# A change to a kernel

A Trainium2 kernel in raw Bass. Each change is traced through the code before it is run; then its result is given, and at the end why.

## The inputs

From the reference program:

~~~python
D_MODEL = 1024
BATCH = 1
SEQ = 256
DEPTH = 2
DEC_BATCH = 8
DEC_SEQ = 4
PAST_LEN = 2048
PAGE_SIZE = 128
GLA_HEADS = 4
GLA_DK = 64
GLA_DV = 128
GLA_RANK = 16
GLA_TAU = 16.0
GLA_CHUNK = 64
GMLP_GROUPS = 4
GMLP_WIDTH = 512
GMLP_CHUNK = 128
CONV_WIDTH = 512
CONV_K = 31
SWA_HEADS = 8
SWA_KV_HEADS = 2
SWA_GROUP = SWA_HEADS // SWA_KV_HEADS
SWA_HEAD_DIM = 64
WINDOW = 128
ROPE_DIM = SWA_HEAD_DIM // 4
ROPE_THETA = 500000.0
N_BRANCH = 4
BRANCH_WIDTH = 512
FFN_HIDDEN = ((8 * D_MODEL // 3 + 255) // 256) * 256
IN_SPLITS = (GLA_HEADS * GLA_DK, GLA_HEADS * GLA_DK, GLA_HEADS * GLA_DV, GLA_HEADS * GLA_DV, GLA_RANK,
             GMLP_WIDTH, GMLP_WIDTH, CONV_WIDTH, CONV_WIDTH,
             SWA_HEADS * SWA_HEAD_DIM, SWA_KV_HEADS * SWA_HEAD_DIM, SWA_KV_HEADS * SWA_HEAD_DIM)
IN_COLS = sum(IN_SPLITS)
NORM_EPS = 1e-6
LN_EPS = 1e-5
kernel_name = "hybrid_gla_gmlp_conv_swa_step"
~~~

The reference program's inputs, by name, type and shape:

~~~text
x_prompt: float32 [1, 256, 1024]
x_sample: float32 [8, 4, 1024]
state_gla: float32 [2, 8, 4, 64, 128]
state_conv: float32 [2, 8, 30, 512]
cache_swa_k: float32 [2, 8, 128, 2, 64]
cache_swa_v: float32 [2, 8, 128, 2, 64]
norm1_g: float32 [2, 1024]
w_in: float32 [2, 1024, 4368]
b_in: float32 [2, 4368]
w_alpha2: float32 [2, 16, 256]
b_alpha: float32 [2, 256]
gla_norm_g: float32 [2, 128]
gmlp_ln_g: float32 [2, 512]
gmlp_ln_b: float32 [2, 512]
w_spatial: float32 [2, 4, 128, 128]
b_spatial: float32 [2, 4, 128]
conv_w: float32 [2, 31, 512]
conv_b: float32 [2, 512]
conv_ln_g: float32 [2, 512]
conv_ln_b: float32 [2, 512]
q_norm_g: float32 [2, 64]
k_norm_g: float32 [2, 64]
sinks: float32 [2, 8]
w_gate: float32 [2, 1024, 4096]
b_gate: float32 [2, 4096]
w_branch: float32 [2, 4, 512, 1024]
w_out: float32 [2, 1024, 1024]
norm2_g: float32 [2, 1024]
w_gate_up: float32 [2, 1024, 5632]
w_down: float32 [2, 2816, 1024]
~~~

## The kernel

This version passes the check below. Parts that the changes do not touch are left out, as marked.

~~~python
import math
from contextlib import ExitStack
import concourse.bass as bass
import numpy as np
from concourse import mybir
DEPTH, D_MODEL, SEQ, DEC_B, DEC_T, PAST = 2, 1024, 256, 8, 4, 2048
WIN, HD, CONV_K, CONV_W = 128, 64, 31, 512
FFN = 2816
IN_COLS = 4368
P = 128
TS = DEC_B * DEC_T
T = SEQ + TS
KC = D_MODEL // P
HC = FFN // P
NSEG = SEQ // 64
HIST = CONV_K - 1
EXT = DEC_T + HIST
NEG = -1.0e30
C_A, C_G, D_Q, D_K, D_V, A_Q, A_K, A_V, A_R, B_U, B_V = 0, 4, 8, 12, 13, 14, 16, 18, 22, 26, 30
NZ = 34
RING = 4
UNIT = P
SLOT = KC * UNIT
DOWN_UNITS = (6, 8, 8)
# ... lines 25 to 30 left out
BLOCKS = DN0 + 3 * KC
TZ, TG = 0, NZ
TB = TG + 4 * KC
TO = TB + 4 * KC
TU = TO + KC
TD = TU + 2 * HC
TILES = TD + KC
C_TILES = 8
LO_ON_VECTOR = ((0, 1, 2, 3, 4, 5, 10), (0, 1, 2, 10))
LO_SWITCH = BR0 + RING
def lo_on_vector(g):
    l, b = divmod(g, BLOCKS)
    return b >= LO_SWITCH or b in LO_ON_VECTOR[l]
LO_AT = []
for _g in range(DEPTH * BLOCKS):
    LO_AT.append(1 + sum(1 for _h in range(_g) if lo_on_vector(_h) == lo_on_vector(_g)))
PER_BANK = [TB // 2 + (TILES - TB) // 4] * 2 + [(TILES - TB) // 4] * 2
assert TB % 2 == 0 and (TILES - TB) % 4 == 0 and (TU - TB) % 4 == 0
_cols, PARAM_AT = 0, {}
for _name, _n in (("b_in", NZ), ("b_gate", 4 * KC), ("norm1", KC), ("norm2", KC), ("b_alpha", 2), ("gla_g", 1),
                  ("gmlp_g", 4), ("gmlp_b", 4), ("conv_w", 4 * CONV_K), ("conv_b", 4), ("conv_g", 4),
                  ("conv_lb", 4), ("q_g", 1), ("k_g", 1), ("sink", 18), ("b_lr", 1)):
    PARAM_AT[_name] = _cols
    _cols += _n
PARAMS = _cols
CONST_AT, _cols = {}, 0
for _name, _n in (("ones", P), ("eps6", 1), ("eps5", 1), ("heads", P), ("ident", P), ("upper", P), ("band", 2 * P),
                  ("new", 2 * (P + TS)), ("seg", T), ("cos", T), ("sin", T),
                  ("gla", 64), ("gla_s", TS), ("of_b", 4 * DEC_B), ("of_4", 2), ("rep", TS), ("spread", P)):
    CONST_AT[_name] = _cols
    _cols += _n
CONSTS = _cols
STEP = dict(
    chunk1=44, chunk2=45, chunk3=46, gla_spread=53, n1_sums=0, n1_rstd=0, n1_sums0=3, n1_rstd0=3, c_gate0=12,
    lr_sums=8, c_gate=8, qk_sq=14, qk_sums=14, qk_rstd=3, qk_turned=20, scores0=25, tok_copied=27, scores1=9,
    exp0=20, exp1=25, probs_turned=21, probs_copied=31, prompt_pv=26, prompt_od=25, smp_scores=27, conv0=35,
    conv1=48, exp_s=33, probs_s_turned=35, probs_s_copied=32, smp_pv=26, smp_od=36, decay_in=24, decay_log=22,
    v_copied=40, decay_exp=35, att_in=41, k_copied=43, gelu=46, chunks=43, smp_old=33, old_out=44, smp_out=47,
# ... lines 69 to 72 left out
CONV_RUNS = (8, 1, 0, 2, 5, 2, 0, 2, 4, 1, 12, 3, 4, 3, 1, 4, 6, 5, 2, 4, 9, 10, 8, 9, 10, 7, 3, 8, 2, 0, 3, 5,
             2, 0, 5, 1, 0, 11, 2, 4, 2, 3, 6, 5, 0, 6, 7, 4, 13, 0, 11, 13, 7, 3)
STORES_PER_LAYER = 9
ORDER = (0, 3, 2, 1)
FIRST = SLOT // 2
UNSCALED = 5
X_SPLIT = KC - 1
FIRST_CONSTS = CONST_AT["heads"]
WARM_UP = 27
CONSTS_AT = 6
GLA_BANKS = (2, 3, 6, 7)
TURN = [(p + 8) % 16 if p < 16 else p for p in range(32)]
BRANCH_IN = ((A_R, "a_out"), (D_Q, "prompt_od"), (C_A, "c_out"), (B_U, "b_out"))
SPLIT_STEPS = {"in1": 1, "in2": 2, "in3": 3}
def bank_of(t):
    return t % 2 if t < TB else (t - TB) % 4
def turn_of(t):
    return t // 2 if t < TB else (t - TB) // 4 + (TB // 2 if bank_of(t) < 2 else 0)
def trunk_program(nc, dram):
    f32, f32r = mybir.dt.float32, mybir.dt.float32r
    ACT, ALU, AX = mybir.ActivationFunctionType, mybir.AluOpType, mybir.AxisListType
    ctx = ExitStack()
    with ctx:
        def sb(name, cols, dt=f32):
            return ctx.enter_context(nc.sbuf_tensor(name, [P, *cols], dt))
        def sem(name):
            return ctx.enter_context(nc.semaphore(name))
# ... lines 100 to 113 left out
        work = sb("work", [6144])
# ... lines 115 to 124 left out
        qz = sb("qz", [4, T])
# ... lines 126 to 131 left out
        rs_m = sb("rs_m", [T])
        q_smp = sb("q_smp", [DEC_B, TS])
        state = sb("state", [2, P])
        ps = ctx.enter_context(nc.psum_tensor("ps", [P, 8, 512], f32))
        def p(name, i=0, n=1):
            at = PARAM_AT[name] + i
            return prm[:, at:at + n]
        def c(name, n=None, i=0):
            at = CONST_AT[name] + i
            return cst[:, at:at + (n or P)]
        added = work[:, 5760:5760 + T]
        sq = work[:, 0:KC * T].rearrange("p (c t) -> p c t", t=T)
        sq5 = work[:, 0:5 * T].rearrange("p (c t) -> p c t", t=T)
        r5 = work[:, 5 * T:10 * T].rearrange("p (c t) -> p c t", t=T)
# ... lines 146 to 156 left out
        bcum, e_pos, k_neg, e_last = gl[:, 0], gl[:, 1], gl[:, 2], gl[:, 3]
        v_tok = zg[:, C_G:C_G + 4, :].rearrange("p a t -> p (a t)")[:, 0:1024]\
            .rearrange("p (a n) -> p a n", a=2)
        v_tok_s = work[:, 2304:2816]
        k_tok = work[:, 2816:3328].rearrange("p (a n) -> p a n", a=2)
        k_tok_s = work[:, 3328:3584]
        att_s = work[:, 3584:3712].rearrange("p (h i) -> p h i", h=4)
        k_own = work[:, 3712:4224].rearrange("p (i n) -> p i n", i=2)
        q_own = work[:, 1152:1152 + 2 * DEC_B * TS].rearrange("p (k b n) -> p k b n", k=2, b=DEC_B)
        old_out = work[:, 2048:2304]
        gla_o = z[:, A_Q:A_Q + 4, :]
        c_sq = z[:, C_G:C_G + 4, :]
# ... lines 169 to 176 left out
        def taps_of(k):
            a = hist_s[:, k, :, 0:DEC_T]
            return bass.AP(tensor=a.tensor, offset=a.offset, ap=[*a.ap, [1, CONV_K]])
# ... lines 180 to 202 left out
        def E(name):
            if name not in ev:
                ev[name] = sem(name)
            return ev[name]
        def steps_of(place):
            def at(step):
                while place[0] < STEP[step]:
                    yield
            return at
        def branch_part(k):
            if k < 4:
                return a_hi[:, k, :], a_lo[:, k, :]
            return x_hi[:, k_slot(KC + k), :], x_lo[:, k_slot(KC + k), :]
        block = ctx.enter_context(nc.Block())
        def slot_free(eng, g):
            if g >= RING:
                eng.wait_ge(blocks_done, g - RING + 1)
        def wait_block(eng, l, b):
            eng.wait_ge(blocks_done, l * BLOCKS + b + 1)
        def wait_lo(eng, g):
            eng.wait_ge(lo_dve if lo_on_vector(g) else lo_pool, LO_AT[g])
        def wait_drained(eng, l, t):
            eng.wait_ge(bank_free[bank_of(t)], l * PER_BANK[bank_of(t)] + turn_of(t) + 1)
        def bank_wait(eng, l, t):
            before = l * PER_BANK[bank_of(t)] + turn_of(t)
            if before:
                eng.wait_ge(bank_free[bank_of(t)], before)
        XN, BR, MG, N2, NX = 0, KC, 3 * KC, 4 * KC, 5 * KC
        def x_part_at(l, k):
            return X_SPLIT + l * (6 * KC) + (k + 1)
        def x_piece(i):
            return dram["x"].rearrange("p (h c t) -> p h c t", h=4, t=T)[:, i]
        @block.sync
        def _(sp):
            def row(name, i):
                return dram[name][i:i + 1].rearrange("a p n -> (a p) n")
            def load(src, g, units):
                slot = g % RING
                if g >= RING:
                    wait_lo(sp, g - RING)
                sp.dma_start(raw[:, slot, 0:units * UNIT], src).then_inc(raw_in[slot], 16)
            def params(l):
                sp.dma_start(prm[:, :], row("params", l)).then_inc(prm_in, 16)
            def params0(at, to):
                sp.dma_start(prm[:, at:to], row("params", 0)[:, at:to])\
                    .then_inc(raw0_in if at == norm1 else prm_in, 16)
            def small_loads(l, i):
                if i == 0:
# ... lines 251 to 273 left out
            for l in range(DEPTH):
# ... lines 275 to 288 left out
                    load(row("w_branch", l * 2 * KC + b), g0 + BR0 + b, 8)
                for b in range(KC):
                    load(row("w_out", l * KC + b), g0 + O0 + b, 8)
                sp.wait_ge(E("gv_done"), l + 1)
                sp.dma_start(row("gmlp_v", l).rearrange("p (c t) -> p c t", c=4), z[:, B_V:B_V + 4, SEQ:T]).then_inc(stored, 16)
                sp.wait_ge(E("state_done"), l + 1)
                sp.dma_start(row("gla_prompt", l), state[:, :, :].rearrange("p a v -> p (a v)")).then_inc(stored, 16)
# ... lines 296 to 300 left out
                sp.wait_ge(E("qk_done"), l + 1)
                sp.dma_start(row("k_prompt", l), z[:, D_K, WIN:SEQ]).then_inc(stored, 16)
                sp.wait_ge(E("qk_sq"), l + 1)
                sp.dma_start(row("v_prompt", l), z[:, D_V, WIN:SEQ]).then_inc(stored, 16)
                sp.wait_ge(E("tok_copied"), l + 1)
                for i, new in enumerate(("v_sample", "k_sample")):
                    sp.dma_start(dram[new][l:l + 1].rearrange("a b t n -> (a b) t n")[:, WIN - DEC_T:WIN, :],
# ... lines 308 to 325 left out
        def _(pe):
            place = [0]
            at = steps_of(place)
            def hi_mm(out, slot, u, rh, rl, start):
                wh = w_hi[:, slot, u * UNIT:(u + 1) * UNIT]
                pe.matmul(out, wh, rh, start=start, stop=False)
                pe.matmul(out, wh, rl, start=False, stop=False)
            def lo_mm(out, slot, u, rh, stop):
                return pe.matmul(out, w_lo[:, slot, u * UNIT:(u + 1) * UNIT], rh, start=False, stop=stop)
            def split_mm(out, slot, u, rh, rl, start, stop):
                hi_mm(out, slot, u, rh, rl, start)
                return lo_mm(out, slot, u, rh, stop)
            def four_rows(bank, i, src):
                for j in range(4):
                    mm = pe.matmul(ps[TS * j:TS * j + TS, bank, i * P:(i + 1) * P], src, c("ident"), start=True, stop=True)
                return mm
            def sum_of(bank, src, event):
                pe.matmul(ps[:, bank, 0:T], c("ones"), src, start=True, stop=True).then_inc(E(event), 1)
            def mixers(l, l1):
                yield from at("n1_sums" if l else "n1_sums0")
# ... lines 346 to 355 left out
                for k in range(KC):
                    part = slice(32 * (k % 4), 32 * (k % 4) + 32)
                    mm = pe.matmul(ps[part, 6, 0:T], w_lr[:, k, :], sq[:, k, :], start=k < 4, stop=k >= 4)
                mm.then_inc(E("lr_sums"), 1)
                yield from at("qk_sums")
                pe.wait_ge(E("qk_sq"), l1)
                pe.wait_ge(E("lr_ready"), l1)
                for k in range(5):
                    mm = pe.matmul(ps[:, 2 + k, 0:T], c("heads"), sq5[:, k, :], start=True, stop=True)
                mm.then_inc(E("qk_sums"), 1)
                yield from at("scores0")
                pe.wait_ge(E("qk_done"), l1)
                for k in range(2):
                    pe.transpose(ps[:, 6, k * P:(k + 1) * P], z[:, D_V, k * P:(k + 1) * P], c("ident"))
                pe.transpose(ps[0:TS, 6, 2 * P:3 * P], z[:, D_V, SEQ:T], c("ident"))
                pe.transpose(ps[0:TS, 6, 3 * P:4 * P], z[:, D_K, SEQ:T], c("ident")).then_inc(E("tok_turned"), 1)
                for j in range(4):
                    for kvh in range(2):
                        r = slice(64 * kvh, 64 * kvh + 64)
                        mm = pe.matmul(ps[:, 2 + kvh, j * P:(j + 1) * P], z[r, D_Q + j, 0:P], z[r, D_K, 0:P],
                                       start=True, stop=True)
                mm.then_inc(E("scores0"), 1)
                for half in range(2):
                    if half:
# ... lines 380 to 393 left out
                    for j in (2 * half, 2 * half + 1):
                        for kvh in range(2):
                            r = slice(64 * kvh, 64 * kvh + 64)
                            mm = pe.matmul(ps[:, 4 - 2 * half + kvh, (j % 2) * 256:(j % 2) * 256 + 256],
                                           z[r, D_Q + j, P:SEQ], z[r, D_K, 0:SEQ], start=True, stop=True)
                    mm.then_inc(E("scores1"), 1)
                yield from at("probs_s_turned")
                pe.wait_ge(E("probs_s"), l1)
# ... lines 402 to 438 left out
                pe.wait_ge(E("probs1_copied"), l1)
                pe.wait_ge(E("tok_copied"), l1)
                for kvh in range(2):
                    r = slice(64 * kvh, 64 * kvh + 64)
# ... lines 443 to 458 left out
                    wait_drained(pe, l, TZ + t)
                for h in range(4):
                    four_rows(6, h, z[:, A_V + h, SEQ:T])
                pe.wait_ge(E("prompt_od"), l1)
                for h in range(4):
                    for a in range(2):
                        mm = pe.transpose(ps[:, 4 + a, h * P:(h + 1) * P], z[:, A_V + h, a * P:(a + 1) * P], c("ident"))
# ... lines 466 to 477 left out
                                          qz[r, 2 * hp + par, tok], start=True, stop=True)
                for hp in range(2):
                    for par in range(2):
                        r = slice(64 * par, 64 * par + 64)
                        mm = pe.matmul(ps[0:TS, 4 + par, 256 + hp * TS:256 + hp * TS + TS], k_neg[r, hp, SEQ:T],
                                       qz[r, 2 * hp + par, SEQ:T], start=True, stop=True)
                mm.then_inc(E("att_in"), 1)
                yield from at("k_turn")
                pe.wait_ge(E("k_last_done"), l1)
                for a in range(2):
                    for k in range(2):
                        pe.transpose(ps[:, 2, (2 * a + k) * P:(2 * a + k + 1) * P], z[:, A_K + k, a * P:(a + 1) * P],
                                     c("ident"))
                for k in range(2):
                    mm = four_rows(3, k, z[:, A_K + k, SEQ:T])
                mm.then_inc(E("k_turned"), 1)
                yield from at("chunks")
                pe.wait_ge(E("att_done"), l1)
# ... lines 496 to 501 left out
                def updates(a):
                    for k in range(2):
                        for odd in range(2):
                            rows = slice(64 * odd, 64 * odd + 64)
                            for par in range(2):
                                o, at_h = slice(64 * par, 64 * par + 64), k * P + 64 * par
                                h = 2 * k + par
                                mm = pe.matmul(ps[o, 4 + odd, k * P:(k + 1) * P], k_tok[rows, a, at_h:at_h + 64],
                                               v_tok[rows, a, h * P:(h + 1) * P], start=True, stop=True)
                    mm.then_inc(E("update"), 1)
                def from_state(ch):
                    pe.wait_ge(E("state_step"), l * NSEG + ch)
                    out = ps[:, 2 + ch // 2, :].rearrange("p (h i) -> p h i", h=4)
                    for k in range(2):
                        mm = pe.matmul(out[:, 2 * k:2 * k + 2, 64 * (ch % 2):64 * (ch % 2) + 64], state[:, k, :],
                                       qz[:, 2 * k:2 * k + 2, ch * 64:ch * 64 + 64], start=False, stop=True,
                                       skip_group_check=True)
                    mm.then_inc(E("chunk_out"), 1)
# ... lines 520 to 537 left out
                mm.then_inc(E("smp_old"), 1)
                yield from at("smp_out")
                pe.wait_ge(E("old_out"), l1)
                for h in range(4):
                    pe.matmul(ps[:, 6, h * TS:h * TS + TS], v_tok_s[0:TS, h * P:(h + 1) * P], att_s[0:TS, h, :],
                              start=h == 0, stop=False, skip_group_check=True)
                of_rows = c("ident").rearrange("p (j r) -> p j r", j=4)[:, :, 0:16].rearrange("p j (h t) -> p j h t", h=4)
                out = ps[:, 6, 0:P].rearrange("p (h b t) -> p b h t", h=4, b=DEC_B)
                for half in range(2):
# ... lines 547 to 588 left out
                pe.wait_ge(E("gm_sq_added"), l1)
                sum_of(5, added, "gm_var")
                yield from at("gv_turned")
                pe.wait_ge(E("gv_done"), l1)
                for g in range(4):
                    for a in range(2):
                        pe.transpose(ps[:, 4 + a, g * P:(g + 1) * P], z[:, B_V + g, a * P:(a + 1) * P], c("ident"))
                for g in range(4):
                    mm = pe.matmul(ps[TS * g:TS * g + TS, 6, 0:P], z[:, B_V + g, SEQ:T], c("ident"), start=True, stop=True)
# ... lines 598 to 606 left out
                for g in range(4):
                    for a in range(2):
                        pe.matmul(ps[:, 4 + a, g * P:(g + 1) * P], gv_tok[:, a, g * P:(g + 1) * P], w_sp[:, g, :],
                                  start=True, stop=True)
                pe.matmul(ps[:, 7, 0:P], gv_tok_s, w_bd[:, :], start=True, stop=True).then_inc(E("mixed"), 1)
            pe.wait_ge(zeroed, 1)
            for _ in range(WARM_UP):
# ... lines 614 to 618 left out
                def z_part(t, u):
                    return split_mm(ps[:, t % 2, 0:T], (g0 + t) % RING, u, x_hi[:, u, :], x_lo[:, u, :], u == 0, u == KC - 1)
# ... lines 621 to 675 left out
                def out_part(t, u):
                    if t == 0:
                        pe.wait_ge(xl_done, x_part_at(l, MG + u))
                    return split_mm(ps[:, t % 4, 0:T], (g0 + O0 + t) % RING, u, m_hi[:, u, :], m_lo[:, u, :], u == 0, u == KC - 1)
# ... lines 680 to 735 left out
        def _(act):
            place = [0]
            at = steps_of(place)
            chain = [0]
            def link(ins, l):
                ins.then_inc(act_link, 1)
                chain[0] += 1
                act.wait_ge(act_link, chain[0])
            def split(g):
                slot = g % RING
                if g < DEPTH * BLOCKS:
                    act.wait_ge(raw_in[slot], 16 * (g // RING + 1))
                    slot_free(act, g)
                    act.activation(w_hi[:, slot, :], raw[:, slot, :], ACT.Copy).then_inc(hi_done, 1)
            def drain_z(l, t):
                wait_block(act, l, Z0 + t)
                ins = act.activation(z[:, t, :], ps[:, t % 2, 0:T], ACT.Identity, bias=p("b_in", t))
                ins.then_inc(bank_free[t % 2], 1)
            def drain_gate(l, t):
                wait_block(act, l, G0 + t)
                act.activation(gate[:, t, :], ps[:, t % 2, 0:T], ACT.Identity, bias=p("b_gate", t)).then_inc(bank_free[t % 2], 1)
            def logs():
                act.preload_act_table_set("natural_log_exp_and_others")
            def rstd(l, out, sums, n, eps, event):
                for o, v in zip(out, sums):
                    ins = act.activation(o, v, ACT.Ln, scale=1.0 / n, bias=c(eps, 1))
                link(ins, l)
                for o in out:
                    ins = act.activation(o, o, ACT.Exp, scale=-0.5)
                ins.then_inc(E(event), 1)
            def gates(l, i):
                for t in (i * KC + KC - 2, i * KC + KC - 1):
                    wait_drained(act, l, TG + t)
                v = gate[:, i * KC:(i + 1) * KC, :]
                act.activation(v, v, ACT.Sigmoid).then_inc(E("gates_done"), 1)
            def conv_out(l, half):
                act.wait_ge(E("conv_sums"), 2 * l + half + 1)
                if half == 0:
                    act.wait_ge(E("conv_samples"), l + 1)
                    for k in range(4):
                        act.activation(z[:, C_A + k, SEQ:T], z[:, C_A + k, SEQ:T], ACT.Identity, bias=p("conv_b", k))
                for i in range(2):
                    k = 2 * half + i
                    ins = act.activation(z[:, C_A + k, 0:SEQ], ps[:, 7, i * SEQ:(i + 1) * SEQ], ACT.Identity, bias=p("conv_b", k))
                ins.then_inc(E("conv_out"), 1)
            def mixers(l, l1):
# ... lines 782 to 789 left out
                for k in range(4):
                    wait_drained(act, l, TZ + C_G + k)
                    ins = act.activation(z[:, C_G + k, :], z[:, C_G + k, :], ACT.Sigmoid, bias=p("b_in", C_G + k))
                ins.then_inc(E("c_gate"), 1)
                yield from at("qk_sq")
                act.wait_ge(const_in, 16)
                act.wait_ge(E("lr_sums"), l1)
                act.wait_ge(xl_done, x_part_at(l, XN + KC - 1))
                for t in (D_V - 1, D_V):
                    wait_drained(act, l, TZ + t)
                act.activation(sq5, z[:, D_Q:D_Q + 5, :], ACT.Square).then_inc(E("qk_sq"), 1)
                yield from at("qk_rstd")
                logs()
                act.wait_ge(E("qk_sums"), l1)
                rstd(l, [r5], [ps[:, 2:7, 0:T]], HD, "eps6", "qk_rstd")
                yield from at("tok_copied")
                act.wait_ge(E("tok_turned"), l1)
                act.activation(vt[:, :, :].rearrange("p a n -> p (a n)"), ps[:, 6, 0:2 * P], ACT.Copy)
                act.activation(vs[0:TS, :, :].rearrange("p a n -> p (a n)"), ps[0:TS, 6, 2 * P:4 * P], ACT.Copy)\
                    .then_inc(E("tok_copied"), 1)
                for kvh in range(2):
                    r = slice(64 * kvh, 64 * kvh + 64)
# ... lines 812 to 862 left out
                link(act.activation(e_pos, e_pos, ACT.Exp, scale=-1.0), l)
                act.activation(e_pos, e_pos, ACT.Ln, bias=1.0).then_inc(E("decay_log"), 1)
                yield from at("v_copied")
                act.wait_ge(E("v_turned"), l1)
                act.activation(v_tok, ps[:, 4:6, :], ACT.Copy)
                act.activation(v_tok_s, ps[:, 6, :], ACT.Copy).then_inc(E("v_copied"), 1)
                yield from at("decay_exp")
                act.wait_ge(E("decay_sum"), l1)
                act.activation(e_pos, bcum, ACT.Exp, scale=1.0 / 16).then_inc(E("e_pos_done"), 1)
                act.activation(k_neg, bcum, ACT.Exp, scale=-1.0 / 16).then_inc(E("e_neg_done"), 1)
                act.wait_ge(E("last_diff"), l1)
                act.activation(e_last, e_last, ACT.Exp, scale=1.0 / 16).then_inc(E("e_last_done"), 1)
                yield from at("k_copied")
                act.wait_ge(E("k_turned"), l1)
                act.activation(k_tok, ps[:, 2, :].rearrange("p (a n) -> p a n", a=2), ACT.Copy)
                act.activation(k_tok_s, ps[:, 3, 0:2 * P], ACT.Copy).then_inc(E("k_copied"), 1)
                yield from at("gelu")
                for t in (NZ - 2, NZ - 1):
                    wait_drained(act, l, TZ + t)
                act.activation(z[:, B_V:B_V + 4, :], z[:, B_V:B_V + 4, :], ACT.Gelu).then_inc(E("v_gelu"), 1)
                act.activation(z[:, B_U:B_U + 4, :], z[:, B_U:B_U + 4, :], ACT.Gelu).then_inc(E("u_gelu"), 1)
                yield from at("old_out")
# ... lines 885 to 893 left out
                link(act.activation(gla_o[:, :, SEQ:T], ps[:, 6, 0:4 * TS].rearrange("p (h i) -> p h i", h=4), ACT.Copy), l)
                act.activation(z[:, A_V:A_V + 4, :], gla_o, ACT.Square).then_inc(E("gla_sq"), 1)
                yield from at("cv_sq")
                act.wait_ge(E("cv_centred"), l1)
# ... lines 898 to 903 left out
                link(act.activation(rs_m[:, :], ps[:, 5, 0:T], ACT.Ln, scale=1.0 / 512, bias=c("eps5", 1)), l)
                act.activation(gla_rs, gla_rs, ACT.Exp, scale=-0.5).then_inc(E("gla_rstd"), 1)
                act.activation(rs_m[:, :], rs_m[:, :], ACT.Exp, scale=-0.5).then_inc(E("cv_rstd"), 1)
                yield from at("r_silu")
                act.activation(z[:, A_R:A_R + 4, :], z[:, A_R:A_R + 4, :], ACT.Silu).then_inc(E("r_silu"), 1)
                yield from at("c_silu")
                act.wait_ge(E("cv_scaled"), l1)
                for k in range(4):
                    ins = act.activation(z[:, C_A + k, :], z[:, C_A + k, :], ACT.Silu, scale=p("conv_g", k),
                                         bias=p("conv_lb", k))
                ins.then_inc(E("c_out"), 1)
                yield from at("a_parts")
# ... lines 916 to 921 left out
                act.wait_ge(E("gm_centred"), l1)
                act.activation(g_sq, z[:, B_V:B_V + 4, :], ACT.Square).then_inc(E("gm_sq"), 1)
                yield from at("gates1")
                gates(l, 1)
                yield from at("gv_done")
                logs()
                act.wait_ge(E("gm_var"), l1)
                rstd(l, [rs_m[:, :]], [ps[:, 5, 0:T]], 512, "eps5", "gm_rstd")
                act.wait_ge(E("gm_scaled"), l1)
                for k in range(4):
                    ins = act.activation(z[:, B_V + k, :], z[:, B_V + k, :], ACT.Identity, scale=p("gmlp_g", k),
                                         bias=p("gmlp_b", k))
                ins.then_inc(E("gv_done"), 1)
                yield from at("gv_copied")
                act.wait_ge(E("gv_turned"), l1)
                act.activation(gv_tok, ps[:, 4:6, :], ACT.Copy)
# ... lines 938 to 942 left out
            def merged_part(l, k):
                act.wait_ge(summed, l * (3 * KC) + (2 * KC + k + 1))
                act.activation(m_hi[:, k, :], gate[:, k, :], ACT.Copy).then_inc(xh_done, 1)
            def branch_input(l, k, src):
                act.activation(branch_part(k)[0], src, ACT.Copy).then_inc(xh_done, 1)
            def normed_part(which, k):
                act.activation(x_hi[:, k, :], x[:, k, :], ACT.Copy, scale=p(f"norm{which}", k)).then_inc(xh_done, 1)
            def xn_part(l, k):
                if k < KC - 1:
                    act.wait_ge(xh_free, l * (KC - 1) + k + 1)
                else:
                    wait_block(act, l, C_TILES - 1)
                act.activation(x_hi[:, k, :], sq[:, k, :], ACT.Copy, scale=p("norm1", k)).then_inc(xh_done, 1)
            def square(k):
                act.activation(sq[:, k, :], x[:, k, :], ACT.Square).then_inc(sq_done, 1)
# ... lines 958 to 1065 left out
        def _(dve):
# ... lines 1067 to 1069 left out
            def link(ins, l):
                ins.then_inc(dve_link, 1)
                chain[0] += 1
                dve.wait_ge(dve_link, chain[0])
            def split(g):
                if g < DEPTH * BLOCKS and lo_on_vector(g):
                    slot = g % RING
                    dve.wait_ge(hi_done, g + 1)
                    dve.tensor_tensor(w_lo[:, slot, :], raw[:, slot, :], w_hi[:, slot, :].bitcast(f32), ALU.subtract)\
                        .then_inc(lo_dve, 1)
            def merged_part(l, k):
                dve.wait_ge(xh_done, x_part_at(l, MG + k))
                dve.tensor_tensor(m_lo[:, k, :], gate[:, k, :], m_hi[:, k, :].bitcast(f32), ALU.subtract).then_inc(xl_done, 1)
            def branch_input(l, k, src):
                hi, lo = branch_part(k)
                dve.wait_ge(xh_done, x_part_at(l, BR + k))
                dve.tensor_tensor(lo, src, hi.bitcast(f32), ALU.subtract).then_inc(xl_done, 1)
            def normed_part(count, which, k):
                dve.wait_ge(xh_done, count)
                dve.scalar_tensor_tensor(out=x_lo[:, k, :], in0=x[:, k, :], scalar=p(f"norm{which}", k),
                                         in1=x_hi[:, k, :].bitcast(f32), op0=ALU.mult, op1=ALU.subtract).then_inc(xl_done, 1)
            def drain_c(l, t):
                if l == 0 and t < UNSCALED:
                    wait_drained(dve, l, TZ + t)
                    dve.tensor_tensor(z[:, t, :], z[:, t, :], rs[:, :], ALU.mult).then_inc(E("c_scaled"), 1)
                    dve.wait_ge(E("c_scaled"), t + 1)
                else:
                    wait_block(dve, l, Z0 + t)
                    dve.tensor_tensor(z[:, t, :], ps[:, t % 2, 0:T], rs[:, :], ALU.mult).then_inc(bank_free[t % 2], 1)
            def bcast(ap, n):
                return ap.unsqueeze(1).to_broadcast([P, n, ap.shape[1]])
# ... lines 1101 to 1153 left out
            def add_chunks(src, event):
                dve.tensor_reduce(added, src.rearrange("p c t -> p t c"), AX.X, ALU.add).then_inc(E(event), 1)
            def layer_norm(l, l1, tile, mean_bank, squared, name):
# ... lines 1157 to 1164 left out
                add_chunks(squared, f"{name}_sq_added")
                yield
                dve.wait_ge(E(f"{name}_rstd"), l1)
                dve.tensor_tensor(t4, t4, bcast(rs_m[:, :], 4), ALU.mult).then_inc(E(f"{name}_scaled"), 1)
            def softmax_in(l, l1, cols, event):
                link(dve.tensor_tensor(small[:, 0, cols], small[:, 0, cols], p("sink", 0, 18)[:, cols], ALU.max), l)
                dve.tensor_scalar(small[:, 1, cols], small[:, 0, cols], -1.0, None, ALU.mult)
                dve.tensor_tensor(small[:, 2, cols], p("sink", 0, 18)[:, cols], small[:, 0, cols], ALU.subtract)\
                    .then_inc(E(event), 1)
            def softmax_out(l, l1, cols, probs, event):
                link(dve.tensor_tensor(small[:, 3, cols], small[:, 3, cols], small[:, 2, cols], ALU.add), l)
                link(dve.reciprocal(small[:, 4, cols], small[:, 3, cols]), l)
                n, m = probs.shape[1], probs.shape[2]
                dve.tensor_tensor(probs, probs, small[:, 4, cols].unsqueeze(2).to_broadcast([P, n, m]), ALU.mult)\
                    .then_inc(E(event), 1)
            def mixers(l, l1, conv_steps):
                dve.wait_ge(const_in, 16)
                yield
                dve.wait_ge(E("qk_rstd"), l1)
                dve.scalar_tensor_tensor(out=z[:, D_Q:D_Q + 4, :], in0=z[:, D_Q:D_Q + 4, :], scalar=p("q_g"), in1=r5[:, 0:4, :],
                                         op0=ALU.mult, op1=ALU.mult)
                dve.scalar_tensor_tensor(out=z[:, D_K, :], in0=z[:, D_K, :], scalar=p("k_g"), in1=r5[:, 4, :],
                                         op0=ALU.mult, op1=ALU.mult).then_inc(E("qk_normed"), 1)
                yield
                dve.wait_ge(E("qk_normed"), l1)
                link(dve.stream_shuffle(r5, z[:, D_Q:D_Q + 5, :], TURN), l)
                link(dve.tensor_tensor(r5, r5, bcast(c("sin", T), 5), ALU.mult), l)
                link(dve.tensor_tensor(z[:, D_Q:D_Q + 5, :], z[:, D_Q:D_Q + 5, :], bcast(c("cos", T), 5), ALU.mult), l)
                dve.tensor_tensor(z[:, D_Q:D_Q + 5, :], z[:, D_Q:D_Q + 5, :], r5, ALU.add).then_inc(E("qk_done"), 1)
                yield
                dve.wait_ge(E("scores0"), l1)
                dve.scalar_tensor_tensor(out=prob0, in0=ps[:, 2:4, :].rearrange("p a (h k) -> p (a h) k", k=P),
                                         scalar=HD ** -0.5, in1=bcast(c("band", P, P), 8), op0=ALU.mult, op1=ALU.add)\
# ... lines 1198 to 1209 left out
                for half in range(2):
                    dve.wait_ge(E("scores1"), 2 * l + half + 1)
                    ins = dve.scalar_tensor_tensor(
                        out=prob1[:, 4 * half:4 * half + 4, :],
# ... lines 1214 to 1252 left out
                dve.wait_ge(E("e_neg_done"), l1)
                dve.tensor_tensor(k_neg, z[:, A_K:A_K + 2, :], k_neg, ALU.mult).then_inc(E("k_neg_done"), 1)
                dve.wait_ge(E("e_last_done"), l1)
                dve.wait_ge(E("k_neg_done"), l1)
                dve.tensor_tensor(z[:, A_K:A_K + 2, :], z[:, A_K:A_K + 2, :], e_last, ALU.mult).then_inc(E("k_last_done"), 1)
                yield
                dve.wait_ge(E("att_in"), l1)
                for par in range(2):
                    for odd in range(2):
                        r = slice(64 * odd, 64 * odd + 64)
                        for hp in range(2):
                            dve.tensor_tensor(attz[r, 2 * hp + par, :, 64 * odd:64 * odd + 64],
                                              ps[r, 4 + par, hp * P:(hp + 1) * P].rearrange("p (a i) -> p a i", a=2),
                                              c("gla", 64)[r].unsqueeze(1).to_broadcast([64, 2, 64]), ALU.mult)
                    ins = dve.tensor_tensor(att_s[0:TS, par:4:2, :], ps[0:TS, 4 + par, 256:256 + 2 * TS].rearrange("p (h i) -> p h i", h=2),
                                            c("gla_s", TS)[0:TS].unsqueeze(1).to_broadcast([TS, 2, TS]), ALU.mult)
                ins.then_inc(E("att_done"), 1)
                dve.wait_ge(E("k_copied"), l1)
                dve.tensor_tensor(k_own, k_tok_s.unsqueeze(1).to_broadcast([P, 2, 2 * P]),
# ... lines 1272 to 1279 left out
                for ch in range(NSEG):
# ... lines 1281 to 1285 left out
                    else:
                        for k in range(2):
                            ins = dve.scalar_tensor_tensor(out=state[:, k, :], in0=state[:, k, :],
                                                           scalar=e_pos[:, k, ch * 64 + 63:ch * 64 + 64],
                                                           in1=ps[:, 4 + ch % 2, k * P:(k + 1) * P], op0=ALU.mult, op1=ALU.add)
                    ins.then_inc(E("state_done") if ch == NSEG - 1 else E("state_step"), 1)
                    if ch < NSEG - 1:
                        dve.wait_ge(E("state_step"), l * NSEG + ch + 1)
# ... lines 1294 to 1362 left out
            def split_half(slot, i, count, signal):
                cols = slice(i * FIRST, i * FIRST + FIRST)
                dve.wait_ge(hi_done if i else hi_half, count)
                dve.tensor_tensor(w_lo[:, slot, cols], raw[:, slot, cols], w_hi[:, slot, cols].bitcast(f32), ALU.subtract)\
                    .then_inc(signal, 1)
# ... lines 1368 to 1488 left out
            def add_squares(n):
                for k in range(1, KC):
                    pool.wait_ge(sq_done, n * KC + (k + 1))
                    if k >= 2:
                        pool.wait_ge(squares, n * (KC - 1) + (k - 1))
                    pool.tensor_tensor(sq[:, 0, :], sq[:, 0, :], sq[:, k, :], ALU.add).then_inc(squares, 1)
# ... lines 1495 to 1503 left out
            def lo_part(g):
                slot = g % RING
                pool.wait_ge(hi_done, g + 1)
                pool.tensor_tensor(w_lo[:, slot, :], raw[:, slot, :], w_hi[:, slot, :].bitcast(f32), ALU.subtract).then_inc(lo_pool, 1)
# ... lines 1508 to 1515 left out
                        pool.tensor_tensor(w_sp[:, :, :], w_sp[:, :, :], c("upper").unsqueeze(1).to_broadcast([P, 4, P]),
                                           ALU.mult).then_inc(E("w_sp_masked"), 1)
# ... lines 1518 to 1530 left out
def k_slot(k):
    if KC <= k < 3 * KC:
        i, u = (k - KC) // 4, (k - KC) % 4
        return 4 * (i % 2) + u
    return k % KC
def constants():
    t = np.zeros((P, CONSTS), np.float32)
    def put(name, a):
        t[0:a.shape[0], CONST_AT[name]:CONST_AT[name] + a.shape[1]] = a
    i = np.arange(P)
    put("ones", np.ones((P, P)))
    put("heads", i[:, None] // HD == i[None, :] // HD)
    half, rope = HD // 8, HD // 4
    put("ident", np.eye(P))
    put("upper", i[:, None] <= i[None, :])
# ... lines 1546 to 1565 left out
    put("cos", cos)
    put("sin", sin)
    put("gla", (i[:, None] % 64) <= np.arange(64)[None, :])
    put("gla_s", (s[:, None] // DEC_T == s[None, :] // DEC_T) & (s[:, None] <= s[None, :]))
    rows, group = np.arange(P) % TS, np.arange(P) // TS
    put("of_b", ((group[:, None, None] == np.arange(4)[None, :, None])
                 & (rows[:, None, None] // DEC_T == b[None, None, :])).reshape(P, 4 * DEC_B))
# ... lines 1573 to 1576 left out
def kernel(**inputs):
# ... lines 1578 to 1580 left out
    L = DEPTH
    def per_feature(v):
        return v.reshape(L, -1, P).transpose(0, 2, 1)
    def blocks(w):
        k, n = w.shape[1] // P, w.shape[2] // P
        return np.ascontiguousarray(w.reshape(L, k, P, n, P).transpose(0, 3, 2, 1, 4)).reshape(L * n, P, k * P)
    heads = np.arange(8).reshape(2, 4).T.reshape(-1)
# ... lines 1588 to 1600 left out
    sink_s = np.broadcast_to(np.tile(np.repeat(sink, DEC_T, 1), (1, 4))[:, :, None], (L, P, 2))
# ... lines 1602 to 1644 left out
    for name, v in arrays.items():
        dram[name] = nc.dram_tensor(f"in_{name}", v.shape, mybir.dt.from_np(v.dtype), kind="ExternalInput").ap()
    for name, shape in outs.items():
        dram[name] = nc.dram_tensor(f"out_{name}", shape, mybir.dt.float32, kind="ExternalOutput").ap()
# ... lines 1649 to 1652 left out
    gla_s = r["out_gla_sample"].reshape(L, P, DEC_B, 2, 128).transpose(0, 2, 3, 1, 4).reshape(L, DEC_B, 4, 64, 128)
# ... lines 1654 to 1661 left out
    return tuple(np.ascontiguousarray(o) for o in out)
~~~

## The check

Each version is built for the chip and then run in the instruction-level simulator with its race detector on. The run must end, and the outputs must be finite and agree with the reference within bounds. A version can fail by a data race, a semaphore race, a deadlock, NaN or inf, wrong values, a read of memory that it has not written, or a refusal by the build. The simulator fills memory that was never written with NaN and refuses most reads of bytes that still belong to an earlier tile.

## Change 1, to the kernel above

~~~diff
--- before.py
+++ after.py
@@ -54,7 +54,7 @@
     _cols += _n
 PARAMS = _cols
 CONST_AT, _cols = {}, 0
-for _name, _n in (("ones", P), ("eps6", 1), ("eps5", 1), ("heads", P), ("ident", P), ("upper", P), ("band", 2 * P),
+for _name, _n in (("ones", P), ("eps6", 1), ("eps5", 1), ("heads", TS), ("of_head", P), ("ident", P), ("upper", P), ("band", 2 * P),
                   ("new", 2 * (P + TS)), ("seg", T), ("cos", T), ("sin", T),
                   ("gla", 64), ("gla_s", TS), ("of_b", 4 * DEC_B), ("of_4", 2), ("rep", TS), ("spread", P)):
     CONST_AT[_name] = _cols
@@ -62,7 +62,7 @@
 CONSTS = _cols
 STEP = dict(
     chunk1=44, chunk2=45, chunk3=46, gla_spread=53, n1_sums=0, n1_rstd=0, n1_sums0=3, n1_rstd0=3, c_gate0=12,
-    lr_sums=8, c_gate=8, qk_sq=14, qk_sums=14, qk_rstd=3, qk_turned=20, scores0=25, tok_copied=27, scores1=9,
+    lr_sums=8, c_gate=8, qk_sq=14, qk_sums=14, qk_rstd=3, qk_turned=15, scores0=25, tok_copied=27, scores1=9,
     exp0=20, exp1=25, probs_turned=21, probs_copied=31, prompt_pv=26, prompt_od=25, smp_scores=27, conv0=35,
     conv1=48, exp_s=33, probs_s_turned=35, probs_s_copied=32, smp_pv=26, smp_od=36, decay_in=24, decay_log=22,
     v_copied=40, decay_exp=35, att_in=41, k_copied=43, gelu=46, chunks=43, smp_old=33, old_out=44, smp_out=47,
@@ -162,6 +162,7 @@
         k_tok_s = work[:, 3328:3584]
         att_s = work[:, 3584:3712].rearrange("p (h i) -> p h i", h=4)
         k_own = work[:, 3712:4224].rearrange("p (i n) -> p i n", i=2)
+        v_heads = work[:, 4224:4352]
         q_own = work[:, 1152:1152 + 2 * DEC_B * TS].rearrange("p (k b n) -> p k b n", k=2, b=DEC_B)
         old_out = work[:, 2048:2304]
         gla_o = z[:, A_Q:A_Q + 4, :]
@@ -289,7 +290,7 @@
                     load(row("w_branch", l * 2 * KC + b), g0 + BR0 + b, 8)
                 for b in range(KC):
                     load(row("w_out", l * KC + b), g0 + O0 + b, 8)
-                sp.wait_ge(E("gv_done"), l + 1)
+                sp.wait_ge(E("gv_done"), 4 * (l + 1))
                 sp.dma_start(row("gmlp_v", l).rearrange("p (c t) -> p c t", c=4), z[:, B_V:B_V + 4, SEQ:T]).then_inc(stored, 16)
                 sp.wait_ge(E("state_done"), l + 1)
                 sp.dma_start(row("gla_prompt", l), state[:, :, :].rearrange("p a v -> p (a v)")).then_inc(stored, 16)
@@ -361,7 +362,14 @@
                 pe.wait_ge(E("qk_sq"), l1)
                 pe.wait_ge(E("lr_ready"), l1)
                 for k in range(5):
-                    mm = pe.matmul(ps[:, 2 + k, 0:T], c("heads"), sq5[:, k, :], start=True, stop=True)
+                    r = slice(TS * (k % 4), TS * (k % 4) + TS)
+                    mm = pe.matmul(ps[r, 2 + k // 4, 0:T], c("heads", TS), sq5[:, k, :], start=True, stop=True)
+                mm.then_inc(E("qk_sums"), 1)
+                yield from at("qk_turned")
+                pe.wait_ge(E("qk_rstd"), l1)
+                for k in range(5):
+                    r = slice(TS * (k % 4), TS * (k % 4) + TS)
+                    mm = pe.matmul(ps[:, 2 + k, 0:T], c("of_head")[r], r5[r, k // 4, :], start=True, stop=True)
                 mm.then_inc(E("qk_sums"), 1)
                 yield from at("scores0")
                 pe.wait_ge(E("qk_done"), l1)
@@ -478,9 +486,9 @@
                                           qz[r, 2 * hp + par, tok], start=True, stop=True)
                 for hp in range(2):
                     for par in range(2):
-                        r = slice(64 * par, 64 * par + 64)
-                        mm = pe.matmul(ps[0:TS, 4 + par, 256 + hp * TS:256 + hp * TS + TS], k_neg[r, hp, SEQ:T],
-                                       qz[r, 2 * hp + par, SEQ:T], start=True, stop=True)
+                        r, h = slice(64 * par, 64 * par + 64), 2 * hp + par
+                        mm = pe.matmul(ps[TS * h:TS * h + TS, 4 + par, 256:256 + TS], k_neg[r, hp, SEQ:T],
+                                       qz[r, h, SEQ:T], start=True, stop=True)
                 mm.then_inc(E("att_in"), 1)
                 yield from at("k_turn")
                 pe.wait_ge(E("k_last_done"), l1)
@@ -489,7 +497,9 @@
                         pe.transpose(ps[:, 2, (2 * a + k) * P:(2 * a + k + 1) * P], z[:, A_K + k, a * P:(a + 1) * P],
                                      c("ident"))
                 for k in range(2):
-                    mm = four_rows(3, k, z[:, A_K + k, SEQ:T])
+                    four_rows(3, k, z[:, A_K + k, SEQ:T])
+                for h in range(4):
+                    mm = pe.matmul(ps[TS * h:TS * h + TS, 3, 2 * P:3 * P], z[:, A_V + h, SEQ:T], c("ident"), start=True, stop=True)
                 mm.then_inc(E("k_turned"), 1)
                 yield from at("chunks")
                 pe.wait_ge(E("att_done"), l1)
@@ -538,9 +548,7 @@
                 mm.then_inc(E("smp_old"), 1)
                 yield from at("smp_out")
                 pe.wait_ge(E("old_out"), l1)
-                for h in range(4):
-                    pe.matmul(ps[:, 6, h * TS:h * TS + TS], v_tok_s[0:TS, h * P:(h + 1) * P], att_s[0:TS, h, :],
-                              start=h == 0, stop=False, skip_group_check=True)
+                pe.matmul(ps[:, 6, 0:P], v_heads, att_s.rearrange("p h i -> p (h i)"), start=True, stop=False, skip_group_check=True)
                 of_rows = c("ident").rearrange("p (j r) -> p j r", j=4)[:, :, 0:16].rearrange("p j (h t) -> p j h t", h=4)
                 out = ps[:, 6, 0:P].rearrange("p (h b t) -> p b h t", h=4, b=DEC_B)
                 for half in range(2):
@@ -589,8 +597,8 @@
                 pe.wait_ge(E("gm_sq_added"), l1)
                 sum_of(5, added, "gm_var")
                 yield from at("gv_turned")
-                pe.wait_ge(E("gv_done"), l1)
                 for g in range(4):
+                    pe.wait_ge(E("gv_done"), 4 * l + g + 1)
                     for a in range(2):
                         pe.transpose(ps[:, 4 + a, g * P:(g + 1) * P], z[:, B_V + g, a * P:(a + 1) * P], c("ident"))
                 for g in range(4):
@@ -758,7 +766,7 @@
                 act.preload_act_table_set("natural_log_exp_and_others")
             def rstd(l, out, sums, n, eps, event):
                 for o, v in zip(out, sums):
-                    ins = act.activation(o, v, ACT.Ln, scale=1.0 / n, bias=c(eps, 1))
+                    ins = act.activation(o, v, ACT.Ln, scale=1.0 / n, bias=c(eps, 1)[0:o.shape[0]])
                 link(ins, l)
                 for o in out:
                     ins = act.activation(o, o, ACT.Exp, scale=-0.5)
@@ -800,8 +808,8 @@
                 act.activation(sq5, z[:, D_Q:D_Q + 5, :], ACT.Square).then_inc(E("qk_sq"), 1)
                 yield from at("qk_rstd")
                 logs()
-                act.wait_ge(E("qk_sums"), l1)
-                rstd(l, [r5], [ps[:, 2:7, 0:T]], HD, "eps6", "qk_rstd")
+                act.wait_ge(E("qk_sums"), 2 * l + 1)
+                rstd(l, [r5[:, 0, :], r5[0:TS, 1, :]], [ps[:, 2, 0:T], ps[0:TS, 3, 0:T]], HD, "eps6", "qk_rstd")
                 yield from at("tok_copied")
                 act.wait_ge(E("tok_turned"), l1)
                 act.activation(vt[:, :, :].rearrange("p a n -> p (a n)"), ps[:, 6, 0:2 * P], ACT.Copy)
@@ -875,6 +883,7 @@
                 yield from at("k_copied")
                 act.wait_ge(E("k_turned"), l1)
                 act.activation(k_tok, ps[:, 2, :].rearrange("p (a n) -> p a n", a=2), ACT.Copy)
+                act.activation(v_heads, ps[:, 3, 2 * P:3 * P], ACT.Copy)
                 act.activation(k_tok_s, ps[:, 3, 0:2 * P], ACT.Copy).then_inc(E("k_copied"), 1)
                 yield from at("gelu")
                 for t in (NZ - 2, NZ - 1):
@@ -927,11 +936,10 @@
                 logs()
                 act.wait_ge(E("gm_var"), l1)
                 rstd(l, [rs_m[:, :]], [ps[:, 5, 0:T]], 512, "eps5", "gm_rstd")
-                act.wait_ge(E("gm_scaled"), l1)
                 for k in range(4):
-                    ins = act.activation(z[:, B_V + k, :], z[:, B_V + k, :], ACT.Identity, scale=p("gmlp_g", k),
-                                         bias=p("gmlp_b", k))
-                ins.then_inc(E("gv_done"), 1)
+                    act.wait_ge(E("gm_scaled"), 4 * l + k + 1)
+                    act.activation(z[:, B_V + k, :], z[:, B_V + k, :], ACT.Identity, scale=p("gmlp_g", k),
+                                   bias=p("gmlp_b", k)).then_inc(E("gv_done"), 1)
                 yield from at("gv_copied")
                 act.wait_ge(E("gv_turned"), l1)
                 act.activation(gv_tok, ps[:, 4:6, :], ACT.Copy)
@@ -1165,7 +1173,11 @@
                 add_chunks(squared, f"{name}_sq_added")
                 yield
                 dve.wait_ge(E(f"{name}_rstd"), l1)
-                dve.tensor_tensor(t4, t4, bcast(rs_m[:, :], 4), ALU.mult).then_inc(E(f"{name}_scaled"), 1)
+                if name == "cv":
+                    dve.tensor_tensor(t4, t4, bcast(rs_m[:, :], 4), ALU.mult).then_inc(E("cv_scaled"), 1)
+                else:
+                    for k in range(4):
+                        dve.tensor_tensor(z[:, tile + k, :], z[:, tile + k, :], rs_m[:, :], ALU.mult).then_inc(E("gm_scaled"), 1)
             def softmax_in(l, l1, cols, event):
                 link(dve.tensor_tensor(small[:, 0, cols], small[:, 0, cols], p("sink", 0, 18)[:, cols], ALU.max), l)
                 dve.tensor_scalar(small[:, 1, cols], small[:, 0, cols], -1.0, None, ALU.mult)
@@ -1180,10 +1192,10 @@
             def mixers(l, l1, conv_steps):
                 dve.wait_ge(const_in, 16)
                 yield
-                dve.wait_ge(E("qk_rstd"), l1)
-                dve.scalar_tensor_tensor(out=z[:, D_Q:D_Q + 4, :], in0=z[:, D_Q:D_Q + 4, :], scalar=p("q_g"), in1=r5[:, 0:4, :],
+                dve.wait_ge(E("qk_sums"), 2 * l + 2)
+                dve.scalar_tensor_tensor(out=z[:, D_Q:D_Q + 4, :], in0=z[:, D_Q:D_Q + 4, :], scalar=p("q_g"), in1=ps[:, 2:6, 0:T],
                                          op0=ALU.mult, op1=ALU.mult)
-                dve.scalar_tensor_tensor(out=z[:, D_K, :], in0=z[:, D_K, :], scalar=p("k_g"), in1=r5[:, 4, :],
+                dve.scalar_tensor_tensor(out=z[:, D_K, :], in0=z[:, D_K, :], scalar=p("k_g"), in1=ps[:, 6, 0:T],
                                          op0=ALU.mult, op1=ALU.mult).then_inc(E("qk_normed"), 1)
                 yield
                 dve.wait_ge(E("qk_normed"), l1)
@@ -1256,6 +1268,7 @@
                 dve.wait_ge(E("k_neg_done"), l1)
                 dve.tensor_tensor(z[:, A_K:A_K + 2, :], z[:, A_K:A_K + 2, :], e_last, ALU.mult).then_inc(E("k_last_done"), 1)
                 yield
+                link(dve.memset(att_s, 0.0), l)
                 dve.wait_ge(E("att_in"), l1)
                 for par in range(2):
                     for odd in range(2):
@@ -1264,8 +1277,9 @@
                             dve.tensor_tensor(attz[r, 2 * hp + par, :, 64 * odd:64 * odd + 64],
                                               ps[r, 4 + par, hp * P:(hp + 1) * P].rearrange("p (a i) -> p a i", a=2),
                                               c("gla", 64)[r].unsqueeze(1).to_broadcast([64, 2, 64]), ALU.mult)
-                    ins = dve.tensor_tensor(att_s[0:TS, par:4:2, :], ps[0:TS, 4 + par, 256:256 + 2 * TS].rearrange("p (h i) -> p h i", h=2),
-                                            c("gla_s", TS)[0:TS].unsqueeze(1).to_broadcast([TS, 2, TS]), ALU.mult)
+                    for h in (par, 2 + par):
+                        r = slice(TS * h, TS * h + TS)
+                        ins = dve.tensor_tensor(att_s[r, h, :], ps[r, 4 + par, 256:256 + TS], c("gla_s", TS)[r], ALU.mult)
                 ins.then_inc(E("att_done"), 1)
                 dve.wait_ge(E("k_copied"), l1)
                 dve.tensor_tensor(k_own, k_tok_s.unsqueeze(1).to_broadcast([P, 2, 2 * P]),
@@ -1539,7 +1553,8 @@
         t[0:a.shape[0], CONST_AT[name]:CONST_AT[name] + a.shape[1]] = a
     i = np.arange(P)
     put("ones", np.ones((P, P)))
-    put("heads", i[:, None] // HD == i[None, :] // HD)
+    put("heads", i[:, None] // HD == np.arange(TS)[None, :] // 16)
+    put("of_head", (i[:, None] % TS % 16 == 0) & (i[:, None] % TS // 16 == i[None, :] // HD))
     half, rope = HD // 8, HD // 4
     put("ident", np.eye(P))
     put("upper", i[:, None] <= i[None, :])
@@ -1566,7 +1581,7 @@
     put("cos", cos)
     put("sin", sin)
     put("gla", (i[:, None] % 64) <= np.arange(64)[None, :])
-    put("gla_s", (s[:, None] // DEC_T == s[None, :] // DEC_T) & (s[:, None] <= s[None, :]))
+    put("gla_s", np.tile((s[:, None] // DEC_T == s[None, :] // DEC_T) & (s[:, None] <= s[None, :]), (4, 1)))
     rows, group = np.arange(P) % TS, np.arange(P) // TS
     put("of_b", ((group[:, None, None] == np.arange(4)[None, :, None])
                  & (rows[:, None, None] // DEC_T == b[None, None, :])).reshape(P, 4 * DEC_B))
~~~

### Trace

1. The hunks, in order.
- Constants: `heads` shrinks to TS=32 columns and `of_head` (P columns) is added, so CONSTS grows by 32 columns (128 bytes per partition).
- STEP: `qk_turned` goes 20 to 15.
- `v_heads = work[:, 4224:4352]` is new.
- SP waits `gv_done` at 4(l+1).
- PE q/k sums: five matmuls into 32-row slices of banks 2 and 3, then a second group into banks 2 to 6; `qk_sums` rises twice per layer.
- `att_in` samples: each head goes to its own 32 partitions, columns 256:288 of banks 4 and 5.
- `k_turned`: four more matmuls into bank 3, columns 256:384.
- `smp_out`: one K=128 matmul replaces four.
- PE waits `gv_done` per group.
- ACT: bias sliced; `rstd` on two pieces; copy of `v_heads`; `gv_done` per tile.
- DVE: `gm_scaled` per tile; q/k scaling reads PSUM; memset of `att_s`; masks per head.
- Host: `heads`, `of_head`, `gla_s` values.

2. Are the q/k sums right? `heads` has entry 1 where i//64 == m//16, so columns 0-15 sum head 0 and 16-31 sum head 1. lhsT is [128,32], rhs `sq5[:, k, :]` is [128,288], output 32 rows. k=0 writes rows 0:32 of bank 2, k=2 rows 64:96, k=3 rows 96:128, k=4 rows 0:32 of bank 3. Each k in bank 2 has its own quadrant, so by the PSUM page of the Trainium skill a `start=True` clears nothing of its neighbours. Every row that ACT reads, `ps[:, 2]` and `ps[0:TS, 3]`, is written.

3. Does the broadcast back select the right row? In `of_head`, p%32 is 0 for head 0 and 16 for head 1; the other rows are 0. For k=3 the operands are `c("of_head")[96:128]` and `r5[96:128, 0, :]`; for k=4 they are rows 0:32 and `r5[0:32, 1, :]`, exactly the second piece that ACT wrote. All 32 rows are finite, so the zero weights add nothing. Both operands start at the same partition (0, 32, 64 or 96), which the TensorE page allows. The row tiles go to different banks, 2+k, so the warning about two row tiles in one bank is not met.

4. Order around `r5` and banks 2 and 3. ACT waits `qk_sums` ≥ 2l+1 (1, then 3), runs two Ln, and links on the second; ACT is a strict FIFO, and the increment belongs to the later instruction. It then runs both Exp, the last raising `qk_rstd`. PE waits `qk_rstd` ≥ l1 before overwriting bank 2, so the Ln reads are over. The bias slice `[0:o.shape[0]]` gives 128 and 32 partitions to match each output.

5. DVE waits `qk_sums` ≥ 2l+2 (2, then 4). Layer 1's first increment gives 3, so DVE cannot pass early. ACT's wait for 3 in layer 1 cannot be met by layer 0, whose total is 2. Each DVE instruction has one PSUM input, `ps[:, 2:6, 0:T]` of shape [128,4,288] or bank 6, which is legal. The later shuffle overwrites `r5`, whose PE reads ended before the second `qk_sums`. PE reuses banks 2 and 6 only after `wait_ge(E("qk_done"), l1)`, which follows these reads.

6. Can PE's new wait at step 15 deadlock? ACT's `qk_rstd` step is 3 but follows `qk_sq` (14) in the generator, so ACT proceeds at once to `qk_sums`. That needs only PE's step 14 group, issued before. Between 14 and 15 PE runs trunk work on tile 15; its low part is not DVE's in either layer ({...,5,10} and {0,1,2,10}) but Pool's, and its bank needs tile 13, which ACT has passed by `wait_drained` on D_V=13. A DVE parked on 2l+2 therefore does not hold PE back. No cycle appears.

7. `sq5`/`r5` aliasing: `r5[:, 0]` is work 1440:1728 and `r5[:, 1]` 1728:2016, inside sq's 0:2304. PE's lr matmuls reading `sq` precede the qk group in PE order, and ACT waits `xl_done` first. The new writes are a subset of the old ones.

8. Sample attention. h=2hp+par: par=0 gives h=0,2 in bank 4, partitions 0:32 and 64:96; par=1 gives h=1,3 in bank 5, partitions 32:64 and 96:128. DVE loops `h in (par, 2 + par)` and reads the same `ps[r, 4 + par, 256:256 + TS]`. The two row halves use different banks. `start=True` clears bits, not data, so the prompt scores in columns 0:256 survive. `gla_s` is tiled to 128 rows, so `[r]` carries the mask.

9. Who fills the rest of `att_s`? The memset covers all 128 by 128, with `link` before the block writes. It moved ahead of the `att_in` wait: could an older reader of work 3584:3712 remain? DVE has already passed `e_last_done`; ACT raises it after waiting `v_turned`, which follows the printed softmax and PV work on PE. The previous layer's `smp_out` is older still. Some aliases of `work` are left out, so a Pool user is not ruled out.

10. `v_heads`. PE writes `ps[32h:32h+32, 3, 256:384]` from `z[:, A_V + h, SEQ:T]`, one quadrant per head; ACT waits `k_turned` and copies them. z tiles 18-21 are overwritten by the Square into A_V, which comes later; gla_o covers tiles 14-17 only. Bits cleared in bank 3 harm no finished data. The copy sits ahead of the `k_copied` increment, and DVE waits on that. By the `old_out` wait PE is behind it too if ACT raises that event, whose line is left out. The range starts where `k_own` ends (4224); hidden aliases there cannot be checked.

11. `smp_out`: out[d, (h,i)] = sum over (h',s) of v_heads times att_s, and the off-diagonal blocks are zero, so it equals the four old products. K=128, M=128, N=128, one bank. The start covers columns 0:128, and the following accumulation finds those bits set.

12. GMLP counts. DVE raises `gm_scaled` four times per layer; ACT waits 4l+k+1 (1..4, 5..8) and raises `gv_done` per tile. PE waits 4l+g+1 before tile g, SP waits 4 and 8. With g=0 free early, PE writes banks 4 and 5: ACT's Ln of bank 5 was linked before `gm_rstd`, and the mean was used before `gm_centred`. DVE and ACT then touch only SBUF. `tile` used as an index in `z[:, tile + k, :]` depends on left-out lines of layer_norm; the printed lines do not contradict an integer there.

13. Host values: `i % TS // 16` groups left to right, giving 0 or 1; shapes 128x32, 128x128 and 128x32 match their columns. FIRST_CONSTS remains 130. `heads` reaches PE after ACT's `const_in` wait through `qk_sq`.

14. No fault was found. The riskiest new access is DVE's read of banks 2 to 6, closed by `dve.wait_ge(E("qk_sums"), 2 * l + 2)` before it and PE's `qk_done` wait after it. What remains is hidden aliasing at work 4224:4352 and the moved memset. The forecast is a pass.

Verdict before the run: it passes the check (chance of passing: 79 in 100).

### Result

The version passed the check. It also gave the right result on a Trainium2 chip.

## Why change 1 passed

A near version failed with a data race:

~~~text
PsumBankConflict: PSUM bank conflict (core 0): Activation READ(ps) and the earlier PE WRITE(ps) both use PSUM bank 2, partitions 0-31, and nothing orders them: the earlier instruction is PE instruction #1017 and engine Activation is only synchronized with PE instructions through #1000.
Prior Instruction I-1890 :  PE Matmult out=[dt.float32@ps_set+1312:[[4096, 32], [1, 128]]] in=[dt.float32@cst_set+290:[[2276, 128], [1, 128]], dt.float32@zg_49_set+5440:[[19008, 128], [1, 32]]] start_tensor_calc=True stop_tensor_calc=True tile_size=(128, 32) tile_position=(0, 0) 
[cut]
~~~

From that version to this one (the hunks that bear on the fault; 2 others are left out):

~~~diff
--- before.py
+++ after.py
@@ -468,6 +468,4 @@
                 for h in range(4):
                     four_rows(6, h, z[:, A_V + h, SEQ:T])
-                for h in range(4):
-                    pe.matmul(ps[TS * h:TS * h + TS, 2, T:T + P], z[:, A_V + h, SEQ:T], c("ident"), start=True, stop=True)
                 pe.wait_ge(E("prompt_od"), l1)
                 for h in range(4):
@@ -500,5 +498,7 @@
                                      c("ident"))
                 for k in range(2):
-                    mm = four_rows(3, k, z[:, A_K + k, SEQ:T])
+                    four_rows(3, k, z[:, A_K + k, SEQ:T])
+                for h in range(4):
+                    mm = pe.matmul(ps[TS * h:TS * h + TS, 3, 2 * P:3 * P], z[:, A_V + h, SEQ:T], c("ident"), start=True, stop=True)
                 mm.then_inc(E("k_turned"), 1)
                 yield from at("chunks")
@@ -874,5 +874,4 @@
                 act.wait_ge(E("v_turned"), l1)
                 act.activation(v_tok, ps[:, 4:6, :], ACT.Copy)
-                act.activation(v_heads, ps[:, 2, T:T + P], ACT.Copy)
                 act.activation(v_tok_s, ps[:, 6, :], ACT.Copy).then_inc(E("v_copied"), 1)
                 yield from at("decay_exp")
@@ -885,4 +884,5 @@
                 act.wait_ge(E("k_turned"), l1)
                 act.activation(k_tok, ps[:, 2, :].rearrange("p (a n) -> p a n", a=2), ACT.Copy)
+                act.activation(v_heads, ps[:, 3, 2 * P:3 * P], ACT.Copy)
                 act.activation(k_tok_s, ps[:, 3, 0:2 * P], ACT.Copy).then_inc(E("k_copied"), 1)
                 yield from at("gelu")
~~~

The place most easily broken is the extra GLA value turn for `v_heads`. Its four matmuls must not write a PSUM bank that ScalarE may still be reading.

The near version put them after `four_rows(6, h, z[:, A_V + h, SEQ:T])`, into `ps[TS * h:TS * h + TS, 2, T:T + P]`. The message's `ps_set+1312` is 2·512 + 288, that is bank 2, column T, with head 0 on partitions 0-31. Its constant offset 290 is `ident`, and 5440 = 18·288 + 256 is `z[:, A_V, SEQ:T]`. The Activation read is not named. It is likely an earlier read in left-out lines, because the new `v_heads` copy waited on `v_turned`, raised after those matmuls.

Here the matmuls go to bank 3, columns 256:384, after `pe.wait_ge(E("k_last_done"), l1)`. That event follows DVE's wait on `e_last_done`, so ScalarE has finished its instructions up to that Exp, earlier PSUM reads among them. The new copy waits on `k_turned` and precedes the `k_copied` increment.

The rule comes from the message and the Trainium skill's PSUM page: two engines on one bank and quadrant need an order, even at disjoint columns. The near version on a chip: not run.

The trace in hindsight. The forecast was right, but the trace only partly covered the risk the near version shows. Step 10 followed `z[:, A_V + h, SEQ:T]` and the copy's `k_turned` wait, yet never asked which ScalarE reads could precede the bank 3 write; `k_last_done` closes that. Step 14 ranked the DVE read of banks 2 to 6 as riskiest.

Step 9 is false in "It moved ahead of the `att_in` wait", and step 14 repeats "the moved memset": the memset of `att_s` is new, since the old code wrote and read only rows 0:TS.

Steps 9, 10 and 12 left doubts on left-out lines: `work` aliases, the `old_out` event and the `tile` index. The pass settles them for the simulator, and the chip run gave the right result.

To carry over. When a change adds matmuls into spare columns of a PSUM bank, find the last reads of that bank and quadrant by other engines, and the wait that puts them before the new write. The wait that the new copy out of the bank makes before it reads does not order those earlier reads.
